# A change to a kernel

A Trainium2 kernel in Tile. Each change is traced through the code before it is run; then its result is given, and at the end why.

## The reference

~~~python
import jax, jax.numpy as jnp
from jax import lax
import numpy as np
D_MODEL = 1024
BATCH = 1
SEQ = 512
DEPTH = 1
CHUNK = 64
HEAD_DIM = 64
N_HEADS_A = 8
N_HEADS_B = 8
WIDTH_A = N_HEADS_A * HEAD_DIM
WIDTH_B = N_HEADS_B * HEAD_DIM
LEFT_CHUNKS = 8
BAND = (LEFT_CHUNKS + 1) * CHUNK
MAX_REL = 128
N_REL = 2 * MAX_REL + 1
SB_BLOCK = 128
N_EXPERTS = 16
N_GROUPS = 4
EXPERTS_PER_GROUP = N_EXPERTS // N_GROUPS
TOP_K = 2
D_EXPERT = 512
ALPHA = (2 * DEPTH) ** 0.25
BETA_INIT = (8 * DEPTH) ** -0.25
LN_EPS = 1e-5
SPLIT_A = 3 * WIDTH_A
SPLIT_B = SPLIT_A + 3 * WIDTH_B
PROJ_COLS = SPLIT_B + 2 * D_MODEL
kernel_name = "hybrid_chunked_relpos_stickbreaking_grouped_moe_deepnorm"
def layer_norm(x, g, b):
    xf = x.astype(jnp.float32)
    mu = jnp.mean(xf, axis=-1, keepdims=True)
    var = jnp.mean(jnp.square(xf - mu), axis=-1, keepdims=True)
    return ((xf - mu) * lax.rsqrt(var + LN_EPS)).astype(x.dtype) * g + b
def chunked_relpos_attention(q, k, v, rel_bias):
    b, h, s, dh = q.shape
    n_chunks = s // CHUNK
    pad = LEFT_CHUNKS * CHUNK
    k_pad = jnp.pad(k, ((0, 0), (0, 0), (pad, 0), (0, 0)))
    v_pad = jnp.pad(v, ((0, 0), (0, 0), (pad, 0), (0, 0)))
    q_chunks = q.reshape(b, h, n_chunks, CHUNK, dh).transpose(2, 0, 1, 3, 4)
    qi = jnp.arange(CHUNK)[:, None]
    kj = jnp.arange(BAND)[None, :]
    dist = pad + qi - kj
    rel_idx = jnp.clip(dist, -MAX_REL, MAX_REL) + MAX_REL
    bias = rel_bias[:, rel_idx].astype(jnp.float32)
    scale = dh ** -0.5
    def one_chunk(args):
        c, qc = args
        start = c * CHUNK
        kb = lax.dynamic_slice_in_dim(k_pad, start, BAND, axis=2)
        vb = lax.dynamic_slice_in_dim(v_pad, start, BAND, axis=2)
        scores = jnp.einsum('bhqd,bhkd->bhqk', qc, kb).astype(jnp.float32) * scale + bias
        valid = (kj + start - pad) >= 0
        scores = jnp.where(valid[None, None], scores, -jnp.inf)
        p = jax.nn.softmax(scores, axis=-1).astype(v.dtype)
        return jnp.einsum('bhqk,bhkd->bhqd', p, vb)
    out = lax.map(one_chunk, (jnp.arange(n_chunks), q_chunks))
    return out.transpose(1, 2, 0, 3, 4).reshape(b, h, s, dh)
def stick_breaking_attention(q, k, v):
    b, h, s, dh = q.shape
    n_blocks = s // SB_BLOCK
    scale = dh ** -0.5
    q_blocks = q.reshape(b, h, n_blocks, SB_BLOCK, dh).transpose(2, 0, 1, 3, 4)
    key_pos = jnp.arange(s)
    def one_block(args):
        blk, qb = args
        q_pos = blk * SB_BLOCK + jnp.arange(SB_BLOCK)
        z = jnp.einsum('bhqd,bhkd->bhqk', qb, k).astype(jnp.float32) * scale
        before = (key_pos[None, :] < q_pos[:, None])[None, None]
        log_beta = jax.nn.log_sigmoid(z)
        log_keep = jnp.where(before, jax.nn.log_sigmoid(-z), 0.0)
        suffix = lax.cumsum(log_keep, axis=3, reverse=True) - log_keep
        a = jnp.where(before, jnp.exp(log_beta + suffix), 0.0).astype(v.dtype)
        return jnp.einsum('bhqk,bhkd->bhqd', a, v)
    out = lax.map(one_block, (jnp.arange(n_blocks), q_blocks))
    return out.transpose(1, 2, 0, 3, 4).reshape(b, h, s, dh)
def hybrid_mixer(x, w_in, rel_bias, w_up_a, w_up_b, w_out):
    b, s, _ = x.shape
    proj = x @ w_in
    qkv_a, qkv_b, gate_logits = jnp.split(proj, [SPLIT_A, SPLIT_B], axis=-1)
    def to_heads(t, n):
        return t.reshape(b, s, 3, n, HEAD_DIM).transpose(2, 0, 3, 1, 4)
    qa, ka, va = to_heads(qkv_a, N_HEADS_A)
    qb, kb, vb = to_heads(qkv_b, N_HEADS_B)
    ya = chunked_relpos_attention(qa, ka, va, rel_bias)
    yb = stick_breaking_attention(qb, kb, vb)
    ya = ya.transpose(0, 2, 1, 3).reshape(b, s, WIDTH_A) @ w_up_a
    yb = yb.transpose(0, 2, 1, 3).reshape(b, s, WIDTH_B) @ w_up_b
    gate_a, gate_b = jnp.split(jax.nn.sigmoid(gate_logits), 2, axis=-1)
    return (gate_a * ya + gate_b * yb) @ w_out
def grouped_top2_moe(x, w_router, b_router, w_gate, w_up, w_down):
    b, s, d = x.shape
    x2d = x.reshape(b * s, d)
    logits = x2d.astype(jnp.float32) @ w_router.astype(jnp.float32) + b_router.astype(jnp.float32)
    probs = jax.nn.softmax(logits, axis=-1)
    grouped = probs.reshape(-1, N_GROUPS, EXPERTS_PER_GROUP)
    group_idx = jnp.argmax(jnp.max(grouped, axis=-1), axis=-1)
    in_group = jnp.take_along_axis(grouped, group_idx[:, None, None], axis=1)[:, 0]
    top_w, top_i = lax.top_k(in_group, TOP_K)
    top_w = top_w / jnp.sum(top_w, axis=-1, keepdims=True)
    expert_id = group_idx[:, None] * EXPERTS_PER_GROUP + top_i
    combine = jnp.sum(jax.nn.one_hot(expert_id, N_EXPERTS, dtype=jnp.float32) * top_w[..., None], axis=1)
    combine = combine.astype(x.dtype)
    out = jnp.zeros_like(x2d)
    for e in range(N_EXPERTS):
        hdn = jax.nn.silu(x2d @ w_gate[e]) * (x2d @ w_up[e])
        out = out + combine[:, e:e + 1] * (hdn @ w_down[e])
    return out.reshape(b, s, d)
def setup_inputs(seed: int = 0) -> dict:
    key = jax.random.key(seed)
    ks = jax.random.split(key, 16)
    f32 = jnp.float32
    col_scale = np.ones((PROJ_COLS,), np.float32)
    col_scale[2 * WIDTH_A:3 * WIDTH_A] = BETA_INIT
    col_scale[SPLIT_A + 2 * WIDTH_B:SPLIT_B] = BETA_INIT
    x = jax.random.normal(ks[0], (BATCH, SEQ, D_MODEL), f32)
    w_in = jax.random.normal(ks[1], (DEPTH, D_MODEL, PROJ_COLS), f32) * D_MODEL ** -0.5 * jnp.asarray(col_scale)
    rel_bias = jax.random.normal(ks[2], (DEPTH, N_HEADS_A, N_REL), f32) * 0.1
    w_up_a = jax.random.normal(ks[3], (DEPTH, WIDTH_A, D_MODEL), f32) * WIDTH_A ** -0.5 * BETA_INIT
    w_up_b = jax.random.normal(ks[4], (DEPTH, WIDTH_B, D_MODEL), f32) * WIDTH_B ** -0.5 * BETA_INIT
    w_out = jax.random.normal(ks[5], (DEPTH, D_MODEL, D_MODEL), f32) * D_MODEL ** -0.5 * BETA_INIT
    ln1_g = 1.0 + 0.02 * jax.random.normal(ks[6], (DEPTH, D_MODEL), f32)
    ln1_b = 0.02 * jax.random.normal(ks[7], (DEPTH, D_MODEL), f32)
    w_router = jax.random.normal(ks[8], (D_MODEL, N_EXPERTS), f32) * D_MODEL ** -0.5
    b_router = 0.01 * jax.random.normal(ks[9], (N_EXPERTS,), f32)
    w_gate = jax.random.normal(ks[10], (DEPTH, N_EXPERTS, D_MODEL, D_EXPERT), f32) * D_MODEL ** -0.5 * BETA_INIT
    w_up = jax.random.normal(ks[11], (DEPTH, N_EXPERTS, D_MODEL, D_EXPERT), f32) * D_MODEL ** -0.5 * BETA_INIT
    w_down = jax.random.normal(ks[12], (DEPTH, N_EXPERTS, D_EXPERT, D_MODEL), f32) * D_EXPERT ** -0.5 * BETA_INIT
    ln2_g = 1.0 + 0.02 * jax.random.normal(ks[13], (DEPTH, D_MODEL), f32)
    ln2_b = 0.02 * jax.random.normal(ks[14], (DEPTH, D_MODEL), f32)
    return {"x": x, "w_in": w_in, "rel_bias": rel_bias, "w_up_a": w_up_a, "w_up_b": w_up_b,
            "w_out": w_out, "ln1_g": ln1_g, "ln1_b": ln1_b, "w_router": w_router,
            "b_router": b_router, "w_gate": w_gate, "w_up": w_up, "w_down": w_down,
            "ln2_g": ln2_g, "ln2_b": ln2_b}
def reference(x, w_in, rel_bias, w_up_a, w_up_b, w_out, ln1_g, ln1_b, w_router,
              b_router, w_gate, w_up, w_down, ln2_g, ln2_b):
    for l in range(DEPTH):
        mixed = hybrid_mixer(x, w_in[l], rel_bias[l], w_up_a[l], w_up_b[l], w_out[l])
        x = layer_norm(ALPHA * x + mixed, ln1_g[l], ln1_b[l])
        ffn = grouped_top2_moe(x, w_router, b_router, w_gate[l], w_up[l], w_down[l])
        x = layer_norm(ALPHA * x + ffn, ln2_g[l], ln2_b[l])
    return x
_drawn_inputs = setup_inputs
def setup_inputs(seed=0):
    import zlib
    import numpy as np
    out = dict(_drawn_inputs(seed))
    spreads = {}
    factors = {'rel_bias': 8.0, 'w_up_a': 4.006, 'b_router': 16.346, 'ln2_g': 7.529, 'ln2_b': 7.885}
    for name, (base, spread) in spreads.items():
        noise = np.random.default_rng([zlib.crc32(name.encode()), seed]).standard_normal(out[name].shape)
        drawn = base * np.exp(spread * noise) if base else spread * noise
        out[name] = __import__('jax').numpy.asarray(drawn.astype(out[name].dtype))
    for name, factor in factors.items():
        out[name] = (out[name] * factor).astype(out[name].dtype)
    return out
~~~

## The kernel

This version passes the check below. Parts that the changes do not touch are left out, as marked.

~~~python
from contextlib import ExitStack
import concourse.bass as bass
import concourse.tile as tile
from concourse import mybir
from concourse._compat import with_exitstack
F32 = mybir.dt.float32
F32R = mybir.dt.float32r
BF = mybir.dt.bfloat16
I32 = mybir.dt.int32
AF = mybir.ActivationFunctionType
OP = mybir.AluOpType
AX = mybir.AxisListType
P = 128
S = 512
D = 1024
KT = D // P
NT = S // P
HD = 64
NE = 16
DE = 512
CAP = 128
ALPHA = 2.0 ** 0.25
EPS = 1e-5
SCALE = HD ** -0.5
NEG = -1.0e30
BIG = 16384
HUGE = 2.0 ** 100
NG = 8
NRAW = 22
NRAW3 = 11
AHEAD = 4
RAW1 = 2
EARLY = 2
RING = 4
NXG = 2
LASTP = 180
WARM = 8
NWO1 = 2
@with_exitstack
def kernel_body(ctx: ExitStack, tc: tile.TileContext, xT, x, wq, wv, relr, wupa, wupb, wout,
                      ln1g, ln1b, wrt, brt, gbc, wg, wu, wd, ln2g, ln2b, out):
    nc = tc.nc
    PSUM = bass.MemoryType.PSUM
    def sb(name, bufs=1, side="left"):
        return tc.tile_pool(name=name, bufs=bufs, side=side, reuse_waits="tile")
    def ps(name):
        return tc.tile_pool(name=name, bufs=1, space=PSUM, reuse_waits="tile")
    const = ctx.enter_context(sb("const"))
    ring = ctx.enter_context(sb("ring"))
    dram = ctx.enter_context(tc.tile_pool(name="dram", bufs=1, space=bass.MemoryType.DRAM))
    ctx.enter_context(nc.allow_non_contiguous_dma(reason="row layouts"))
    x1d = dram.tile([S, D], F32, name="x1d")
    accd = dram.tile([S, D], F32, name="accd")
    jp = const.tile([P, P], I32, name="jp")
    nc.gpsimd.iota(jp, pattern=[[1, P]], base=0, channel_multiplier=-1)
    ident = const.tile([P, P], F32, name="ident")
    nc.vector.tensor_scalar(ident, jp, 0.0, None, op0=OP.is_equal)
    identb = const.tile([P, P], BF, name="identb")
    nc.vector.tensor_scalar(identb, jp, 0.0, None, op0=OP.is_equal)
    sbmask = const.tile([P, P], BF, name="sbmask")
    nc.vector.tensor_scalar(sbmask, jp, 0.0, NEG, op0=OP.is_ge, op1=OP.mult)
    tri = const.tile([P, P], BF, name="tri")
    nc.vector.tensor_scalar(tri, jp, 0.0, None, op0=OP.is_gt)
    half = const.tile([P, 1], F32, name="half")
    nc.gpsimd.memset(half, 0.5)
    mhalf = const.tile([P, 1], F32, name="mhalf")
    nc.gpsimd.memset(mhalf, -0.5)
    ones = const.tile([P, P], BF, name="ones")
    nc.gpsimd.memset(ones, 1.0)
    onesf = const.tile([P, P], F32, name="onesf")
    nc.gpsimd.memset(onesf, 1.0)
    slots = const.tile([P, P], F32, name="slots")
    nc.gpsimd.iota(slots, pattern=[[1, P]], base=1, channel_multiplier=0,
                   allow_small_or_imprecise_dtypes=True)
    off4 = const.tile([P, NT], F32, name="off4")
    nc.gpsimd.iota(off4, pattern=[[-P, NT]], base=1, channel_multiplier=0,
                   allow_small_or_imprecise_dtypes=True)
    c16 = const.tile([P, NE], F32, name="c16")
    nc.gpsimd.iota(c16, pattern=[[-1, NE]], base=NE, channel_multiplier=0, allow_small_or_imprecise_dtypes=True)
    tokf = const.tile([P, NT, NE], F32, name="tokf")
    nc.gpsimd.iota(tokf, pattern=[[P, NT], [0, NE]], base=BIG, channel_multiplier=1,
                   allow_small_or_imprecise_dtypes=True)
    part = const.tile([P, 1], BF, name="part")
    nc.gpsimd.iota(part, pattern=[[0, 1]], base=0, channel_multiplier=1, allow_small_or_imprecise_dtypes=True)
    aux = const.tile([P, NT], BF, name="aux")
    nc.gpsimd.iota(aux, pattern=[[P, NT]], base=-BIG, channel_multiplier=0,
                   allow_small_or_imprecise_dtypes=True)
    wide = const.tile([P, 512], BF, name="wide")
    nc.vector.memset(wide, 1.0)
    ordered, pe_order = [False], [False]
    def ko(ins):
        pe = pe_order[0] and ins.ins.engine == mybir.EngineType.PE
        return tc.keep_in_program_order(ins) if ordered[0] or pe else ins
    def split_hi(raw, eng="a"):
        hi = ring.tile([P, 1024], F32R, name="whi", bufs=RING)
        lo = ring.tile([P, 1024], F32R, name="wlo", bufs=RING)
        if eng == "a":
            ko(nc.scalar.activation(hi, raw, AF.Copy))
        else:
            ko(nc.vector.tensor_copy(hi, raw))
        return raw, hi, lo
    def split_lo(raw, hi, lo, eng="v"):
        e = nc.vector if eng == "v" else nc.gpsimd
        ko(e.tensor_tensor(lo, raw, hi.bitcast(F32), op=OP.subtract))
        return hi, lo
    def split(raw, eng="a", leng="v"):
        return split_lo(*split_hi(raw, eng), leng)
    def split_w(src):
        raw = raw1.tile([P, 1024], F32, name="raw", bufs=RAW1)
        nc.sync.dma_start(raw, src)
        return split(raw)
    def busy(o, n):
        for _ in range(n):
            ko(nc.tensor.matmul(o, wide[:, :P], wide, start=True, stop=True))
    def mm3(o, ahi, alo, bhi, blo, start, stop):
        ko(nc.tensor.matmul(o, ahi, bhi, start=start, stop=False))
        ko(nc.tensor.matmul(o, ahi, blo, start=False, stop=False))
        ko(nc.tensor.matmul(o, alo, bhi, start=False, stop=stop))
# ... lines 119 to 127 left out
    at = e_at.enter_context(sb("at", side="right"))
    aps = e_at.enter_context(ps("aps"))
    xhi = xpool.tile([P, KT, S], F32R, name="xhi")
    xlo = xpool.tile([P, KT, S], F32R, name="xlo")
    VT = []
    OH = [opool.tile([P, 4, S], F32R, name=f"ohi{b}") for b in range(2)]
    OL = [opool.tile([P, 4, S], F32R, name=f"olo{b}") for b in range(2)]
    def load_x(c, first):
        raw = at.tile([P, 1024], F32, name="xr", bufs=2)
        if c == 0:
            w = raw1.tile([P, 1024], F32, name="raw", bufs=RAW1)
            hi = ring.tile([P, 1024], F32R, name="whi", bufs=RING)
            lo = ring.tile([P, 1024], F32R, name="wlo", bufs=RING)
# ... lines 141 to 143 left out
        for k, cs in enumerate(parts):
            n = 2 // len(parts)
            nc.sync.dma_start(raw[:, cs].rearrange("p (k t) -> p k t", k=n),
                              xT[(2 * c + k) * P:(2 * c + k + n) * P].rearrange("(k p) t -> p k t", p=P))
            if c == 0:
                nc.scalar.dma_start(w[:, cs], first[:, cs])
        for k in range(2):
            cs = slice(k * 512, (k + 1) * 512)
            nc.scalar.activation(xhi[:, 2 * c + k], raw[:, cs], AF.Copy)
            nc.vector.tensor_tensor(xlo[:, 2 * c + k], raw[:, cs], xhi[:, 2 * c + k].bitcast(F32), op=OP.subtract)
            if c == 0:
                nc.scalar.activation(hi[:, cs], w[:, cs], AF.Copy)
                nc.vector.tensor_tensor(lo[:, cs], w[:, cs], hi[:, cs].bitcast(F32), op=OP.subtract)
        return (hi, lo) if c == 0 else None
    def values(b):
        VT.append(at.tile([P, NT, 512], F32, name=f"v{b}"))
        acc = [aps.tile([P, 512], F32, name="s" if i < 2 else "tp", bufs=2) for i in range(NT)]
        for c in range(4):
            w = load_x(c, wv[b, c]) if b == 0 else None
            hi, lo = w or split_w(wv[b, c])
            for k in range(2):
                for i in range(NT):
                    kt = 2 * c + k
                    ts = slice(i * P, (i + 1) * P)
                    mm3(acc[i], xhi[:, kt, ts], xlo[:, kt, ts], hi[:, k * 512:(k + 1) * 512],
                        lo[:, k * 512:(k + 1) * 512], kt == 0, kt == KT - 1)
        for i in range(NT):
            nc.scalar.activation(VT[b][:, i], acc[i], AF.Copy)
    def project(col, done, psum=None):
        st = {}
        def step(kt):
            if kt == 0:
                st["w"] = split_w(wq[col])
                st["o"] = psum() if psum else aps.tile([P, S], F32, name="pj", bufs=3)
            hi, lo = st["w"]
            cs = slice(kt * P, (kt + 1) * P)
            mm3(st["o"], hi[:, cs], lo[:, cs], xhi[:, kt], xlo[:, kt], kt == 0, kt == KT - 1)
            if kt == KT - 1:
                done(st["o"])
        return [lambda kt=kt: step(kt) for kt in range(KT)]
    def qk_proj(b, pr):
        heads = [[], []]
        sgn = -SCALE if b == 0 else SCALE
        def q_done(pq):
            for h in range(2):
                hs = slice(h * HD, (h + 1) * HD)
                q = at.tile([P, S], F32R, name="q", bufs=4)
                nc.scalar.activation(q[0:HD], pq[hs], AF.Copy, scale=sgn)
                nc.vector.scalar_tensor_tensor(q[HD:P], pq[hs], sgn, q[0:HD].bitcast(F32),
                                               op0=OP.mult, op1=OP.subtract)
                heads[h].append(q)
        def k_done(pk):
            for h in range(2):
                hs = slice(h * HD, (h + 1) * HD)
                k1 = at.tile([P, S], F32R, name="k1", bufs=4)
                k2 = at.tile([P, S], F32R, name="k2", bufs=4)
                for z in range(2):
                    nc.scalar.activation(k1[z * HD:(z + 1) * HD], pk[hs], AF.Copy)
                for z in range(2):
                    nc.vector.tensor_tensor(k2[z * HD:(z + 1) * HD], pk[hs], k1[0:HD].bitcast(F32),
                                            op=OP.subtract)
                heads[h] += [k1, k2]
        return project(12 * b + pr, q_done), project(12 * b + 4 + pr, k_done), heads
    def scores(hd, i, mask):
        q, k1, k2 = hd
        n = (i + 1) * P
        nn = max(n, 256)
        s = aps.tile([P, S], F32, name="s", bufs=2)
        qs = q[:, i * P:(i + 1) * P]
        ko(nc.tensor.matmul(s[:, :nn], qs, k1[:, :nn], start=True, stop=False))
        ko(nc.tensor.matmul(s[:, :nn], qs, k2[:, :nn], start=False, stop=not mask))
        if mask:
            ko(nc.tensor.matmul(s[:, n - P:n], identb, sbmask, start=False, stop=True))
        return s
    class Head:
        def __init__(self, b, pr, h, hd):
            self.b, self.h, self.head, self.hd = b, h, 2 * pr + h, hd
            self.p, self.off = [], 0
        def S(self, i):
            (self.softmax if self.b == 0 else self.sticks)(i)
        def softmax(self, i):
            if i == 0:
                self.tb = at.tile([P, S], F32, name="bt", bufs=2)
# ... lines 227 to 229 left out
                self.st = at.tile([P, 3, NT], F32, name="st", bufs=2)
# ... lines 231 to 233 left out
            l = at.tile([P, S], F32, name="l", bufs=2)
            nc.vector.tensor_tensor_reduce(l[:, :n], s[:, :n], self.tb[:, S - n:], scale=1.0, scalar=-NEG,
                                           op0=OP.add, op1=OP.min, accum_out=st[:, 0, i:i + 1])
            p = at.tile([P, S], F32, name="p", bufs=6)
# ... lines 238 to 242 left out
        def sticks(self, i):
            n = (i + 1) * P
            s = scores(self.hd, i, True)
            kp = at.tile([P, S], F32, name="l", bufs=2)
            nc.scalar.activation(kp[:, :n], s[:, :n], AF.Sigmoid, scale=-1.0)
            bt = at.tile([P, S], F32, name="bt", bufs=2)
            nc.scalar.activation(bt[:, :n], s[:, :n], AF.Sigmoid)
            g = at.tile([P, S], F32, name="g", bufs=2)
            nc.vector.tensor_tensor_scan(g[:, :n][:, ::-1], kp[:, :n][:, ::-1], kp[:, :n][:, ::-1],
                                         1.0, op0=OP.mult, op1=OP.bypass)
            p = at.tile([P, S], F32, name="p", bufs=6)
# ... lines 254 to 256 left out
        def T(self, u):
            if u == 0:
                self.pT = at.tile([P, 1280], F32, name="pT", bufs=2)
            tp = aps.tile([P, S], F32, name="tp", bufs=2)
# ... lines 261 to 270 left out
        def V(self, pv):
            hs = slice(self.h * HD, (self.h + 1) * HD)
            cs = slice(self.head * HD, (self.head + 1) * HD)
            off = 0
            for j in range(NT):
                n = S - j * P
                ko(nc.tensor.matmul(pv[hs, j * P:], VT[self.b][:, j, cs], self.pT[:, off:off + n],
                                    start=j == 0, stop=j == NT - 1))
                off += n
    logits = []
    def gate(c, b, g, psum=None):
        def done(pg):
            if phase[0]:
                nc.scalar.activation(g, pg, AF.Sigmoid)
            else:
                nc.scalar.activation(g, pg, AF.Copy)
                logits.append(g)
        return project(24 + 8 * b + c, done, psum)
    early, queue, phase = {}, [], [0]
    for n in range(NG):
        c, b = divmod(n, 2)
        early[c, b] = gpool.tile([P, S], F32, name=f"ge{n}")
        queue += gate(c, b, early[c, b])
    def run(steps, n=KT):
        for f in steps[:n]:
            f()
        del steps[:n]
    pe_order[0] = True
    pairs = [(b, pr) for b in range(2) for pr in range(4)]
    busy(aps.tile([P, S], F32, name="pv", bufs=1), WARM)
# ... lines 301 to 306 left out
    def products(k):
        b, pr = pairs[k // 2]
        if k % 2 == 0:
            pvs.append(aps.tile([P, S], F32, name="pv", bufs=1))
        heads_[k].V(pvs[-1])
        if k % 2:
            nc.scalar.activation(OH[b][:, pr], pvs[-1], AF.Copy)
            nc.vector.tensor_tensor(OL[b][:, pr], pvs[-1], OH[b][:, pr].bitcast(F32), op=OP.subtract)
    pvs = []
    for k in range(2 * len(pairs)):
# ... lines 317 to 321 left out
        H = Head(b, pr, k % 2, heads[k % 2])
        if k % 2 == 0:
            nxt = None
            if k // 2 + 1 < len(pairs):
                Q, K, nxt = qk_proj(*pairs[k // 2 + 1])
                F = [Q, K]
            else:
                F = [queue, queue]
# ... lines 330 to 355 left out
    products(14)
    run(queue, 2)
    H.T(1)
    run(queue, 2)
    H.T(2)
    run(queue, 3)
    products(15)
    run(queue, len(queue))
    pe_order[0] = False
    e_at.close()
    e_m = ExitStack()
    keep = ctx.enter_context(sb("keep"))
    raw3 = ctx.enter_context(sb("raw3"))
    x1p = e_m.enter_context(sb("x1"))
    mp = e_m.enter_context(sb("m"))
    mps = e_m.enter_context(ps("mps"))
    xn = [raw3.tile([P, D], F32, name=f"raw{NRAW + 8 + i}") for i in range(NT - 1)]
    xn.append(x1p.tile([P, D], F32, name="xn"))
    lnw = x1p.tile([P, 2, D], F32, name="lnw")
    nc.scalar.dma_start(lnw[:, 0], ln1g.to_broadcast([P, D]))
    nc.scalar.dma_start(lnw[:, 1], ln1b.to_broadcast([P, D]))
    wr = mp.tile([P, KT, NE], F32, name="wr")
    nc.scalar.dma_start(wr, wrt.rearrange("(k p) e -> p k e", p=P))
    gb = mp.tile([P, 2, KT], F32, name="gb")
    nc.scalar.dma_start(gb, gbc)
    br = mp.tile([1, NE], F32, name="br")
    nc.scalar.dma_start(br, brt)
    wrb = mp.tile([P, KT, NE], F32, name="wrb")
    nc.gpsimd.tensor_tensor(wrb, wr, gb[:, 1, :, None].to_broadcast([P, KT, NE]), op=OP.mult)
    nc.gpsimd.tensor_tensor(wr, wr, gb[:, 0, :, None].to_broadcast([P, KT, NE]), op=OP.mult)
    for i in range(NT):
        nc.scalar.dma_start(xn[i], x[i * P:(i + 1) * P])
    MH, ML = ([raw3.tile([P, KT, P], F32R, name=f"raw{NRAW + 2 * i + n}") for i in range(NT)] for n in range(2))
    rsum = mp.tile([P, 2, NE], F32, name="rsum")
    for k, t in enumerate((wr, wrb)):
        nc.vector.tensor_reduce(rsum[:, k], t.rearrange("p k e -> p e k"), axis=AX.X, op=OP.add)
    nc.vector.tensor_tensor(rsum[0:1, 1], rsum[0:1, 1], br, op=OP.add)
    pgb = mps.tile([P, 2, NE], F32, name="tx")
    nc.tensor.matmul(pgb, onesf, rsum, start=True, stop=True)
    gbw = mp.tile([P, 2, NE], F32, name="gbw")
    nc.vector.tensor_copy(gbw, pgb)
    wo = []
    for c2 in range(KT // 2):
        gates = {}
        for c in (2 * c2, 2 * c2 + 1):
            for b in range(2):
                if (c, b) in early:
                    g = early[c, b]
                else:
                    g = mp.tile([P, S], F32, name=f"g{b}", bufs=2)
                    run(gate(c, b, g, lambda: mps.tile([P, S], F32, name="a", bufs=3)))
                gates[c, b] = g
        for b, wup in enumerate((wupa, wupb)):
            hi, lo = split_w(wup[c2])
            for c in (2 * c2, 2 * c2 + 1):
                g = gates[c, b]
                pu = mps.tile([P, S], F32, name="a", bufs=3)
                for kt in range(4):
                    cs = slice(kt * 256 + (c % 2) * P, kt * 256 + (c % 2) * P + P)
                    mm3(pu, hi[:, cs], lo[:, cs], OH[b][:, kt], OL[b][:, kt], kt == 0, kt == 3)
                nc.vector.tensor_tensor(g, g, pu, op=OP.mult)
        if c2 == 3:
            wo = [split_w(wout[0, c]) for c in range(NWO1)]
        for c in (2 * c2, 2 * c2 + 1):
            m = gates[c, 0]
            nc.vector.tensor_tensor(m, m, gates[c, 1], op=OP.add)
            for i in range(NT):
                ts = slice(i * P, (i + 1) * P)
                nc.scalar.activation(MH[i][:, c], m[:, ts], AF.Copy)
                nc.vector.tensor_tensor(ML[i][:, c], m[:, ts], MH[i][:, c].bitcast(F32), op=OP.subtract)
    e_g.close()
    e_x.close()
    e_o.close()
    e_r1.close()
    rawp = ctx.enter_context(sb("raw2", side="right"))
    mp2 = e_m.enter_context(sb("m2"))
    loaded, nbig = [], [0]
    nwo = 8 - NWO1
    rota = [*range(nwo, NRAW), *range(nwo)]
    rota += [NRAW + n for n in (0, 1, 2, 3, 8, 4, 5, 6, 9, 7, 10)]
    def slot(n):
        return n if n < nwo else rota[(n - nwo) % len(rota)]
    def place(n, dt=F32):
        return (rawp if n < NRAW else raw3).tile([P, 1024], dt, name=f"raw{n}")
    def big(dt=F32):
        n = slot(nbig[0])
        nbig[0] += 1
        return place(n, dt)
    def load2(src):
        raw = big()
        nc.sync.dma_start(raw, src)
        return raw
    wo_raw = [load2(wout[c // 4, c % 4]) for c in range(NWO1, 8)]
    wo += [split(r) for r in wo_raw[:4 - NWO1]]
    stream = []
    for e in range(NE + 1):
        gu = [] if e == NE else [src[e, 2 * c * P:(2 * c + 2) * P].rearrange("(k p) f -> p k f", p=P)
                                 for c in range(4) for src in (wg, wu)]
        stream += gu[:AHEAD]
        if e:
            stream += [wd[e - 1, c * P:(c + 1) * P] for c in range(4)]
        stream += gu[AHEAD:]
    def prefetch(hold=False, queue=nc.sync):
        n = len(loaded)
        if n < len(stream):
            raw = big()
            if hold:
                ko(nc.gpsimd.memset(raw[0:1, 0:1], 0.0))
            o = raw if len(stream[n].shape) == 2 else raw.rearrange("p (k f) -> p k f", k=2)
            ko(queue.dma_start(o, stream[n]))
            loaded.append(raw)
    used = []
    def next_w(hi=False):
        n = len(used)
        k = n % 12
        if hi:
            used.append(n)
            return split_hi(loaded[n])
        pool = n < LASTP and k in (1, 4, 7, 10)
        r = split(loaded[n], "v" if k == 9 and n > 8 else "a", "g" if pool else "v")
        used.append(n)
        if n >= 4:
            prefetch()
        return r
    po = [mps.tile([P, 512], F32, name="o", bufs=4) for _ in range(NT)]
    for c in range(4):
        hi, lo = wo[c]
        for i in range(NT):
            for k in range(2):
                kt = 2 * c + k
                ts = slice(i * P, (i + 1) * P)
                ws = slice(k * 512, (k + 1) * 512)
                mm3(po[i], MH[i][:, kt], ML[i][:, kt], hi[:, ws], lo[:, ws], kt == 0, kt == KT - 1)
    stt = [mp.tile([P, 2, 6], F32, name=f"lnst{i}") for i in range(NT)]
    def residual(i, hf, po):
        hs = slice(hf * 512, (hf + 1) * 512)
        ko(nc.vector.scalar_tensor_tensor(xn[i][:, hs], xn[i][:, hs], ALPHA, po, op0=OP.mult, op1=OP.add))
        ko(nc.vector.bn_stats(stt[i][:, hf], xn[i][:, hs]))
    for i in range(NT):
        residual(i, 0, po[i])
    wo = [split(r) for r in wo_raw[4 - NWO1:]]
    for _ in range(NRAW):
        prefetch()
    def small(name, dt=F32):
        return mp.tile([P, NT, NE], dt, name=name)
    oh1, oh2, lofs = small("oh1"), small("oh2"), small("lofs")
    lg = keep.tile([P, NT, NE], F32, name="lg")
    mb = keep.tile([P, NT, NE], BF, name="mb")
    pos = keep.tile([P, NT, NE], F32, name="pos")
    vmax = keep.tile([P, NT], F32, name="vmax")
    rs = keep.tile([P, NT], F32, name="rs")
    idx = keep.tile([P, NE], I32, name="idx")
    lp = mps.tile([P, 2, NT, NE], F32, name="tx")
    mvs = []
    def bc(t, n):
        return t[:, :, None].to_broadcast([P, NT, n])
    xts = {}
    def router_t(i, hf):
        tp = mps.tile([P, 512], F32, name="a", bufs=3)
        for k in range(4):
            kt = 4 * hf + k
            ko(nc.tensor.transpose(tp[:, k * P:(k + 1) * P], xn[i][:, kt * P:(kt + 1) * P], ident))
        xt = xts[i, hf] = mp.tile([P, 512], F32, name=f"g{hf}", bufs=2)
        if hf and i == NT - 1:
            for cs in (slice(0, 256), slice(256, 512)):
                ko(nc.scalar.activation(xt[:, cs], tp[:, cs], AF.Copy))
        else:
            ko(nc.scalar.activation(xt, tp, AF.Copy))
    def router_m(i, hf):
        for k in range(4):
            ko(nc.tensor.matmul(lp[:, hf, i], xts[i, hf][:, k * P:(k + 1) * P], wr[:, 4 * hf + k],
                                start=k == 0, stop=k == 3))
    def norm_stats(i):
        mv = mp.tile([P, 4], F32, name="lnmv", bufs=4)
        mvs.append(mv)
        ko(nc.vector.bn_aggr(mv[:, 0:2], stt[i].rearrange("p a b -> p (a b)")))
        ko(nc.vector.tensor_scalar(mv[:, 1:2], mv[:, 1:2], EPS, None, op0=OP.add))
        ko(nc.gpsimd.tensor_tensor(mv[:, 2:3], mv[:, 1:2], half, op=OP.pow))
        ko(nc.gpsimd.tensor_tensor(rs[:, i:i + 1], mv[:, 1:2], mhalf, op=OP.pow))
    def offset_mean(i):
        ko(nc.vector.scalar_tensor_tensor(lofs[:, i], gbw[:, 0], mvs[i][:, 0:1], lp[:, 0, i],
                                          op0=OP.mult, op1=OP.subtract))
    def offsets(i):
        ko(nc.vector.scalar_tensor_tensor(lofs[:, i], gbw[:, 1], mvs[i][:, 2:3], lofs[:, i],
                                          op0=OP.mult, op1=OP.subtract))
    x1s = []
    def norm(i):
        mv = mvs[i]
        ko(nc.vector.scalar_tensor_tensor(mv[:, 3:4], mv[:, 0:1], -1.0, rs[:, i:i + 1], op0=OP.mult, op1=OP.mult))
        ko(nc.scalar.activation(xn[i], xn[i], AF.Identity, bias=mv[:, 3:4], scale=rs[:, i:i + 1]))
        for k, op in enumerate((OP.mult, OP.add)):
            for hs in (h0, h1):
                ko(nc.gpsimd.tensor_tensor(xn[i][:, hs], xn[i][:, hs], lnw[:, k, hs], op=op))
    def store(d, i, hs=slice(0, D)):
        ko(nc.sync.dma_start(d[i * P:(i + 1) * P, hs], x1s[i][:, hs]))
    def first_max(src, v, oh, scale, known=False):
        if not known:
            ko(nc.vector.tensor_reduce(v, src, axis=AX.X, op=OP.max))
        en = mp.tile([P, NE], F32, name="en", bufs=2)
        ko(nc.vector.scalar_tensor_tensor(en, src, v, c16, op0=OP.is_equal, op1=OP.mult))
        k = mp.tile([P, 1], F32, name="kk", bufs=2)
        ko(nc.vector.tensor_reduce(k, en, axis=AX.X, op=OP.max))
        ko(nc.vector.tensor_scalar(oh, en, k, scale, op0=OP.is_equal, op1=OP.mult))
    pp = mps.tile([P, NT, NE], F32, name="o", bufs=4)
    def route(i):
        ko(nc.vector.tensor_tensor_reduce(lg[:, i], lp[:, 1, i], lofs[:, i], scale=1.0, scalar=NEG,
                                          op0=OP.add, op1=OP.max, accum_out=vmax[:, i:i + 1]))
        first_max(lg[:, i], vmax[:, i:i + 1], oh1[:, i], HUGE, True)
        gm = mp.tile([P, 4], F32, name="gm", bufs=2)
        o4 = oh1[:, i].rearrange("p (g e) -> p g e", g=4)
        ko(nc.vector.tensor_reduce(gm, o4, axis=AX.X, op=OP.max))
        u = mp.tile([P, NE], F32, name="u", bufs=2)
        ko(nc.vector.tensor_tensor(u, lg[:, i], oh1[:, i], op=OP.subtract))
        q = mp.tile([P, NE], F32, name="q2", bufs=2)
        ko(nc.vector.scalar_tensor_tensor(q.rearrange("p (g e) -> p g e", g=4),
                                          gm[:, :, None].to_broadcast([P, 4, 4]), -HUGE,
                                          u.rearrange("p (g e) -> p g e", g=4), op0=OP.add, op1=OP.add))
        v2 = mp.tile([P, 1], F32, name="v2", bufs=2)
        first_max(q, v2, oh2[:, i], 1.0)
        ko(nc.vector.scalar_tensor_tensor(mb[:, i], oh1[:, i], 1.0 / HUGE, oh2[:, i], op0=OP.mult, op1=OP.add))
    def positions(i):
        ko(nc.tensor.matmul(pp[:, i], tri, mb[:, i], start=True, stop=i == 0))
        for j in range(i):
            ko(nc.tensor.matmul(pp[:, i], ones, mb[:, j], start=False, stop=j == i - 1))
        ko(nc.vector.scalar_tensor_tensor(pos[:, i], pp[:, i], 1.0, mb[:, i], op0=OP.add, op1=OP.mult))
    def slot_onehot(e, oh=None, a=0, b=NT):
        if oh is None:
            oh = keep.tile([P, NT, P], BF, name="oh", bufs=2)
        ko(nc.vector.tensor_tensor(oh[:, a:b], slots[:, None, :].to_broadcast([P, b - a, P]),
                                   pos[:, a:b, e:e + 1].to_broadcast([P, b - a, P]), op=OP.is_equal))
        return oh
    def slot_rows(e, oh, pi):
        for i in range(NT):
            ko(nc.tensor.matmul(pi, oh[:, i], part, start=i == 0, stop=False))
            ko(nc.tensor.matmul(pi, oh[:, i], aux[:, i:i + 1], start=False, stop=i == NT - 1))
    def slot_tables(a, b, ohs, psum, tag):
        n = 3 if ohs else 5
        pi = psum.tile([P, b - a, n], F32, **tag)
        for e in range(a, b):
            oh = ohs[e] if ohs else lateoh
            for i in range(NT):
                ko(nc.tensor.matmul(pi[:, e - a], oh[:, i], wp[:, i, e, :n], start=i == 0, stop=i == NT - 1))
        if not ohs:
            rows = keep.tile([P, b - a, 1], F32, name="rows")
            ko(nc.vector.tensor_reduce(rows, pi[:, :, 3:5], axis=AX.X, op=OP.add))
            ko(nc.vector.tensor_scalar(idx[:, a:b], rows[:, :, 0], float(BIG), None, op0=OP.add))
        ko(nc.vector.tensor_reduce(wsl[:, a:b], pi[:, :, 0:3], axis=AX.X, op=OP.add))
    lateoh = None
    p2 = {}
    def out_proj(i, a, b):
        ts = slice(i * P, (i + 1) * P)
        if a == 0:
            p2[i] = mps.tile([P, 512], F32, name="o", bufs=4)
        for kt in range(a, b):
            hi, lo = wo[kt // 2]
            ws = slice((kt % 2) * 512, (kt % 2 + 1) * 512)
            mm3(p2[i], MH[i][:, kt], ML[i][:, kt], hi[:, ws], lo[:, ws], kt == 0, kt == KT - 1)
        if b == KT:
            residual(i, 1, p2[i])
    ordered[0] = True
    h0, h1 = slice(0, 512), slice(512, D)
    for i in range(NT):
        x1s.append(mp2.tile([P, D], F32, name="x1o") if i == NT - 1 else xn[i])
        out_proj(i, 0, 2)
        if i == 0:
            router_t(0, 0)
        else:
            router_t(i - 1, 1)
            norm(i - 1)
            store(x1d, i - 1)
            if i < 3:
                store(accd, i - 1)
        out_proj(i, 2, 3)
        if i == 0:
            router_m(0, 0)
            router_t(1, 0)
        else:
            router_m(i - 1, 1)
            offset_mean(i - 1)
            offsets(i - 1)
            route(i - 1)
        out_proj(i, 3, 5)
        if i == 0:
            router_m(1, 0)
            router_t(2, 0)
        elif i == 1:
            router_t(3, 0)
        out_proj(i, 5, 7)
        if i < 2:
            router_m(2 + i, 0)
        out_proj(i, 7, KT)
        norm_stats(i)
        if 0 < i < NT - 1:
            positions(i - 1)
        if i == 2:
            ohs = [slot_onehot(e, None, 0, 2) for e in range(2)]
        if i < NT - 1:
            for n in range(EARLY + (i == 1)):
                prefetch()
        else:
            prefetch(queue=nc.scalar)
            prefetch()
    router_t(3, 1)
    offset_mean(3)
    for hs in (h0, h1):
        ko(nc.vector.scalar_tensor_tensor(x1s[3][:, hs], xn[3][:, hs], mvs[3][:, 0:1], lnw[:, 0, hs],
                                          op0=OP.subtract, op1=OP.mult))
    router_m(3, 1)
    positions(2)
    for hs in (h0, h1):
        ko(nc.scalar.activation(x1s[3][:, hs], x1s[3][:, hs], AF.Copy, scale=rs[:, 3:4]))
        ko(nc.gpsimd.tensor_tensor(x1s[3][:, hs], x1s[3][:, hs], lnw[:, 1, hs], op=OP.add))
    for hs in (h0, h1):
        store(x1d, 3, hs)
    store(accd, 2)
    offsets(3)
    route(3)
    positions(3)
    xgb = [keep.tile([P, D], F32, name=f"xg{j}") for j in range(NXG)]
    for t in xgb:
        nc.gpsimd.memset(t, 0.0)
    def gather(e):
        ko(nc.gpsimd.indirect_dma_start(
            out=xgb[e % NXG], out_offset=None, in_=x1d,
            in_offset=bass.IndirectOffsetOnAxis(ap=idx[:, e:e + 1], axis=0),
            bounds_check=S - 1, oob_is_err=False))
    pis = []
    for e in range(2):
        slot_onehot(e, ohs[e], 2, 4)
        pis.append(mps.tile([P, 1], F32, name="o", bufs=4))
        slot_rows(e, ohs[e], pis[e])
    for e in range(2):
        ko(nc.vector.tensor_scalar(idx[:, e:e + 1], pis[e], float(BIG), None, op0=OP.add))
        gather(e)
    pre = [next_w(hi=True) for _ in range(4)]
    prefetch(True)
    store(accd, 3)
    pr = keep.tile([P, NT, NE], F32, name="pr")
    ko(nc.vector.tensor_tensor(pr, lg, bc(vmax, NE), op=OP.subtract))
    ko(nc.vector.tensor_tensor(pr, pr, bc(rs, NE), op=OP.mult))
    ko(nc.scalar.activation(pr, pr, AF.Exp))
    pc = mps.tile([P, NE], F32, name="o", bufs=4)
    for i in range(NT):
        ko(nc.tensor.matmul(pc, ones, mb[:, i], start=i == 0, stop=i == NT - 1))
    ci = keep.tile([P, 1], I32, name="ci")
    cm = mp.tile([P, 1], F32, name="cm")
    for n in range(2):
        split_lo(*pre[n], "v")
    ko(nc.vector.tensor_reduce(cm, pc, axis=AX.X, op=OP.max))
    ko(nc.vector.tensor_copy(ci, cm))
    e_m.close()
    ep = ctx.enter_context(sb("ep"))
    eps_ = ctx.enter_context(ps("eps"))
    for n in range(NRAW3 - NT * EARLY):
        prefetch(n == 0)
    for n in range(2, 4):
        split_lo(*pre[n], "g")
    cnt = nc.values_load(ci[0:1, 0:1], min_val=0, max_val=S)
    wet = keep.tile([P, NE, NT], F32, name="wet")
    wp = keep.tile([P, NT, NE, 5], BF, name="wp")
    nc.gpsimd.tensor_copy(wp[:, :, :, 3], part[:, None, :].to_broadcast([P, NT, NE]))
    nc.gpsimd.tensor_copy(wp[:, :, :, 4], bc(aux, NE))
    wsl = keep.tile([P, NE], F32, name="wsl")
    def token_weights():
        sm = ep.tile([P, NT, 1], F32, name="sm")
        rest = wet.rearrange("p e t -> p t e")
        for k, out in enumerate((pr, rest)):
            ko(nc.vector.tensor_reduce(sm, pr, axis=AX.X, op=OP.add))
            ko(nc.vector.reciprocal(sm, sm))
            ko(nc.vector.scalar_tensor_tensor(out, pr, (1.0, 1.0 / ALPHA)[k], sm.to_broadcast([P, NT, NE]),
                                              op0=OP.mult, op1=OP.mult))
            if k == 0:
                ko(nc.vector.tensor_tensor(pr, pr, mb, op=OP.mult))
        for k in range(3):
            ko(nc.vector.tensor_copy(wp[:, :, :, k], rest))
            if k < 2:
                new = ep.tile([P, NT, NE], F32, name=f"rest{k}")
                ko(nc.vector.tensor_tensor(new, rest, wp[:, :, :, k], op=OP.subtract))
                rest = new
    xgt = {}
    def transpose_x(e, hf):
        gh, gl = xgt[e, hf] = [ep.tile([P, 4, P], F32R, name=n, bufs=3) for n in ("gh", "gl")]
        xg = xgb[e % NXG]
        tp = eps_.tile([P, 512], F32, name="tx")
        for k in range(4):
            kt = 4 * hf + k
            ko(nc.tensor.transpose(tp[:, k * P:(k + 1) * P], xg[:, kt * P:(kt + 1) * P], ident))
        t3_ = tp.rearrange("p (k t) -> p k t", k=4)
        ko(nc.scalar.activation(gh, t3_, AF.Copy))
        ko(nc.vector.tensor_tensor(gl, t3_, gh.bitcast(F32), op=OP.subtract))
    def weights():
        return pre.pop(0)[-2:]
    def ahead():
        if len(used) < len(stream) and len(pre) < RING - 1:
            pre.append(next_w())
    def down(e, hh, hl):
        py = [eps_.tile([P, 512], F32, name=f"py{j}") for j in range(2)]
        def mm(c, hf, hi, lo):
            ws = slice(hf * 512, (hf + 1) * 512)
            mm3(py[hf], hh[:, c], hl[:, c], hi[:, ws], lo[:, ws], c == 0, c == 3)
        if e == NE - 1:
            yh, yl = big(F32R), big(F32R)
            w4 = []
            for hf in range(2):
                for c in range(4):
                    if hf == 0:
                        w4.append(weights())
                    mm(c, hf, *w4[c])
                    if hf == 0:
                        ahead()
                ws = slice(hf * 512, (hf + 1) * 512)
                ko(nc.scalar.activation(yh[:, ws], py[hf], AF.Copy))
                ko(nc.vector.tensor_tensor(yl[:, ws], py[hf], yh[:, ws].bitcast(F32), op=OP.subtract))
            return yh, yl
        for c in range(4):
            if e + 2 < NE and c in (0, 2):
                transpose_x(e + 2, c // 2)
            hi, lo = weights()
            for hf in range(2):
                mm(c, hf, hi, lo)
            ahead()
        y = ep.tile([P, D], F32, name="y")
        for hf in range(2):
            ko(nc.scalar.activation(y[:, hf * 512:(hf + 1) * 512], py[hf], AF.Copy))
# ... lines 780 to 782 left out
    def general():
        names = [slot(nbig[0] + n) for n in range(6)]
        nbig[0] += 6
        def at_(n, shape=None):
            t = place(names[n])
            return t if shape is None else t[:, :shape[0] * shape[1]].rearrange("p (k t) -> p k t", k=shape[0])
        with tc.If(cnt > CAP):
            ov = ep.tile([P, NT, NE], F32, name="ov")
            nc.vector.tensor_scalar(ov, pos, float(CAP), -float(BIG), op0=OP.is_gt, op1=OP.mult)
            nc.vector.tensor_tensor(ov, ov, tokf, op=OP.add)
            oi = ep.tile([P, NE, NT], I32, name="oi")
            nc.vector.tensor_copy(oi.rearrange("p e t -> p t e"), ov)
            oid = dram.tile([P, NE, NT], I32, name="oid")
            nc.gpsimd.dma_start(oid, oi)
            wed = dram.tile([P, NE, NT], F32, name="wed")
            nc.gpsimd.dma_start(wed, wet)
            with tc.For_i(0, NE, 1) as ei:
                oe = ep.tile([P, 1, NT], I32, name="oe")
                nc.gpsimd.dma_start(oe, oid[:, bass.ds(ei, 1)])
                we = ep.tile([P, 1, NT], F32, name="we")
                nc.gpsimd.dma_start(we, wed[:, bass.ds(ei, 1)])
                for i in range(NT):
# ... lines 805 to 807 left out
                    for hf in range(2):
                        tp = eps_.tile([P, 512], F32, name="tx")
# ... lines 810 to 813 left out
                    gu = [eps_.tile([P, DE], F32, name=f"py{j}") for j in range(2)]
# ... lines 815 to 825 left out
                    tp = eps_.tile([P, 512], F32, name="tx")
# ... lines 827 to 831 left out
                    for hf in range(2):
                        yp = eps_.tile([P, 512], F32, name="th")
# ... lines 834 to 847 left out
    def hidden_t(h):
        tp = eps_.tile([P, 512], F32, name="th")
        for k in range(4):
            ko(nc.tensor.transpose(tp[:, k * P:(k + 1) * P], h[:, k * P:(k + 1) * P], ident))
        hh = ep.tile([P, 4, P], F32R, name="hh")
        hl = ep.tile([P, 4, P], F32R, name="hl")
        t3_ = tp.rearrange("p (k t) -> p k t", k=4)
        ko(nc.scalar.activation(hh, t3_, AF.Copy))
        ko(nc.vector.tensor_tensor(hl, t3_, hh.bitcast(F32), op=OP.subtract))
        return hh, hl
    lnw2, base = [], []
    def final_loads():
        for src in (ln2g, ln2b):
            lnw2.append(big())
            nc.sync.dma_start(lnw2[-1], src.to_broadcast([P, D]))
        gid = ep.tile([P, NT + 1], F32, name="gid")
        ko(nc.vector.tensor_copy(gid[:, NT:], idx[:, NE - 1:]))
        ko(nc.vector.tensor_scalar(gid[:, :NT], off4, gid[:, NT:], None, op0=OP.add))
        for i in range(NT):
            ko(nc.vector.tensor_scalar(sel[:, i * P:(i + 1) * P], slots, gid[:, i:i + 1], None, op0=OP.is_equal))
    def final_base():
        for i in range(NT):
            base.append(big())
            nc.sync.dma_start(base[i], accd[i * P:(i + 1) * P])
    sel = ep.tile([P, S], F32R, name="sel")
    transpose_x(0, 0)
    for e in range(NE):
        pgu = [eps_.tile([P, DE], F32, name=n, bufs=2) for n in ("pg", "pu")]
        for c in range(8):
            if c == 2 and e:
                hid = hidden_t(h)
            if e == 0 and c in (2, 4, 6):
                transpose_x(c // 4, c // 2 % 2 if c < 4 else c // 2 % 2)
            if c == AHEAD and e:
                down(e - 1, *hid)
            late = e + 3 < NE
            if e == 0 and c == 1:
                token_weights()
            if e == 0 and c == 3:
                slot_tables(0, 2, ohs, eps_, dict(name="th"))
                lateoh = slot_onehot(2)
            if e == 0 and c == 5:
                slot_tables(2, 3, {}, eps_, dict(name="th"))
            if c == 6 and late:
                slot_tables(e + 3, e + 4, {}, eps_, dict(name="th"))
            hi, lo = weights()
            gh, gl = xgt[e, c // 4]
            for k in range(2):
                kt = c // 2 * 2 + k
                ws = slice(k * 512, (k + 1) * 512)
                mm3(pgu[c % 2], gh[:, kt % 4], gl[:, kt % 4], hi[:, ws], lo[:, ws], kt == 0, kt == KT - 1)
            if c == 7:
                h = ep.tile([P, DE], F32, name="h")
                ko(nc.scalar.activation(h, pgu[0], AF.Silu))
                ko(nc.vector.scalar_tensor_tensor(h, pgu[1], wsl[:, e:e + 1], h, op0=OP.mult, op1=OP.mult))
            ahead()
            if e == NE - 1 and c == 1:
                final_loads()
            if c == (3 if e else 5) and late:
                lateoh = slot_onehot(e + 3)
            if c == (3 if e else 5) and e + 2 < NE:
                gather(e + 2)
            if e == NE - 1 and c == 5:
                ordered[0] = False
                general()
                ordered[0] = True
                final_base()
    hid = hidden_t(h)
    yhl = down(NE - 1, *hid)
    pf, mvs, xos = {}, [], []
    def combine(i, hf):
        ws = slice(hf * 512, (hf + 1) * 512)
        pf[i, hf] = eps_.tile([P, 512], F32, name=("pg", "pu")[hf], bufs=2)
        for n in range(2):
            ko(nc.tensor.matmul(pf[i, hf], sel[:, i * P:(i + 1) * P], yhl[n][:, ws], start=n == 0, stop=n == 1))
    def norm_add(i, hf):
        ws = slice(hf * 512, (hf + 1) * 512)
        if hf == 0:
            mvs.append(ep.tile([P, 8], F32, name="mv", bufs=4))
        mv = mvs[i]
        ko(nc.vector.tensor_tensor_reduce(base[i][:, ws], pf[i, hf], base[i][:, ws], scale=1.0, scalar=0.0,
                                          op0=OP.add, op1=OP.add, accum_out=mv[:, hf:hf + 1]))
    def norm_square(i):
        mv = mvs[i]
        ko(nc.vector.tensor_scalar(mv[:, 2:3], mv[:, 0:1], mv[:, 1:2], -1.0 / D, op0=OP.add, op1=OP.mult))
        sq = big()
        for hf in range(2):
            ws = slice(hf * 512, (hf + 1) * 512)
            ko(nc.scalar.activation(sq[:, ws], base[i][:, ws], AF.Square, bias=mv[:, 2:3],
                                    accum_out=mv[:, 3 + hf:4 + hf]))
    def norm_gain(i):
        xos.append(big())
        ko(nc.vector.scalar_tensor_tensor(xos[i], base[i], mvs[i][:, 2:3], lnw2[0], op0=OP.add, op1=OP.mult))
    def norm_dev(i):
        mv = mvs[i]
        ko(nc.vector.tensor_tensor(mv[:, 5:6], mv[:, 3:4], mv[:, 4:5], op=OP.add))
        ko(nc.vector.tensor_scalar(mv[:, 5:6], mv[:, 5:6], 1.0 / D, EPS / ALPHA ** 2, op0=OP.mult, op1=OP.add))
        ko(nc.gpsimd.tensor_tensor(mv[:, 6:7], mv[:, 5:6], mhalf, op=OP.pow))
        ko(nc.scalar.activation(xos[i], xos[i], AF.Copy, scale=mv[:, 6:7]))
    def norm_out(i):
        xo = xos[i]
        for hf in range(2):
            ws = slice(hf * 512, (hf + 1) * 512)
            ko((nc.gpsimd if i < 2 else nc.vector).tensor_tensor(xo[:, ws], xo[:, ws], lnw2[1][:, ws], op=OP.add))
        nc.sync.dma_start(out[i * P:(i + 1) * P], xo)
# ... lines 953 to 984 left out
def kernel(x, w_in, rel_bias, w_up_a, w_up_b, w_out, ln1_g, ln1_b, w_router, b_router,
# ... lines 986 to 997 left out
    def up(a):
        return c(a[0].reshape(4, P, 4, 256).transpose(2, 1, 0, 3)).reshape(4, P, 1024)
# ... lines 1000 to 1009 left out
    for name, a in host.items():
        arrays[f"in_{name}_dram"] = a
        args.append(nc.dram_tensor(f"in_{name}_dram", a.shape, mybir.dt.from_np(a.dtype),
                                   kind="ExternalInput").ap())
    args.append(nc.dram_tensor("out_0_dram", (S, D), F32, kind="ExternalOutput").ap())
    with tile.TileContext(nc, schedule_with_timeline_sim=True) as tc:
        kernel_body(tc, *args)
    r = run_bass_kernel_spmd(nc, [arrays], core_ids=[0])
    return r.results[0]["out_0_dram"].reshape(1, S, D)
~~~

## The check

Each version is built for the chip and then run in the instruction-level simulator with its race detector on. The run must end, and the outputs must be finite and agree with the reference within bounds. A version can fail by a data race, a semaphore race, a deadlock, NaN or inf, wrong values, a read of memory that it has not written, or a refusal by the build. The simulator fills memory that was never written with NaN and refuses most reads of bytes that still belong to an earlier tile. Tile gives a tile its slot at its first write; tiles of one tag take their slots in the order in which the code first writes them, while other ready work may be reordered; a deadlock over slots is found when the kernel is built.

## Change 1, to the kernel above

~~~diff
--- before.py
+++ after.py
@@ -429,6 +429,7 @@
     e_r1.close()
     rawp = ctx.enter_context(sb("raw2", side="right"))
     mp2 = e_m.enter_context(sb("m2"))
+    xgb = [keep.tile([P, D], F32, name=f"xg{j}") for j in range(NXG)]
     loaded, nbig = [], [0]
     nwo = 8 - NWO1
     rota = [*range(nwo, NRAW), *range(nwo)]
@@ -458,7 +459,7 @@
     def prefetch(hold=False, queue=nc.sync):
         n = len(loaded)
         if n < len(stream):
-            raw = big()
+            raw = big() if n >= NXG else xgb[n]
             if hold:
                 ko(nc.gpsimd.memset(raw[0:1, 0:1], 0.0))
             o = raw if len(stream[n].shape) == 2 else raw.rearrange("p (k f) -> p k f", k=2)
@@ -471,8 +472,8 @@
         if hi:
             used.append(n)
             return split_hi(loaded[n])
-        pool = n < LASTP and k in (1, 4, 7, 10)
-        r = split(loaded[n], "v" if k == 9 and n > 8 else "a", "g" if pool else "v")
+        pool = n < LASTP and k in (2, 5, 9)
+        r = split(loaded[n], "v" if k == 3 and n > 8 else "a", "g" if pool else "v")
         used.append(n)
         if n >= 4:
             prefetch()
@@ -494,7 +495,7 @@
     for i in range(NT):
         residual(i, 0, po[i])
     wo = [split(r) for r in wo_raw[4 - NWO1:]]
-    for _ in range(NRAW):
+    for _ in range(NRAW + NXG):
         prefetch()
     def small(name, dt=F32):
         return mp.tile([P, NT, NE], dt, name=name)
@@ -671,9 +672,6 @@
     offsets(3)
     route(3)
     positions(3)
-    xgb = [keep.tile([P, D], F32, name=f"xg{j}") for j in range(NXG)]
-    for t in xgb:
-        nc.gpsimd.memset(t, 0.0)
     def gather(e):
         ko(nc.gpsimd.indirect_dma_start(
             out=xgb[e % NXG], out_offset=None, in_=x1d,
~~~

### Trace

1. The hunks, in order.
 - Hunk 1 creates the two `xg0`/`xg1` tiles ([128, 1024] F32, pool `keep`) before the stream starts.
 - Hunk 2 makes `prefetch` use `xgb[n]` for n = 0, 1 and `big()` from n = 2.
 - Hunk 3 changes which `k = n % 12` split on GpSimd (2, 5, 9 for 1, 4, 7, 10) and moves the VectorE `hi` copy from k = 9 to k = 3.
 - Hunk 4 raises the first prefetch burst from 22 to 24.
 - Hunk 5 deletes the late `xgb` creation and its two zero memsets.

2. Space. The same two 4 KiB tiles of `keep` were already written before `e_m.close()`, so both versions have them live together with `m`, `m2` and `x1`. The pool has the same tags and shapes. No growth follows.

3. The first burst. With 24 calls, n = 0 and 1 go to `xgb[0]` and `xgb[1]`, and n = 2..23 take 22 `big()` tiles, namely big 6..27 after the six `load2` tiles. The old burst took the same big 6..27. The view `raw.rearrange("p (k f) -> p k f", k=2)` suits a [128, 1024] tile, and `stream[0]`, `stream[1]` are `wg[0]`, `wu[0]` rows 0..255. Each DMA fills its whole tile.

4. Do the deleted memsets leave unwritten rows for `transpose_x`? `gather(e)` has `bounds_check=S - 1, oob_is_err=False`, so an empty slot (index 0 + 16384) is not written. Its row now keeps weight numbers from the stream DMA, which are finite. In expert 0, `h` is multiplied by `wsl[:, e:e + 1]`, which is 0 for an empty slot, so such a row contributes 0. NaN does not come from here.

5. Who reads `xgb[0]` as weights, and when? `loaded[0]` is `xgb[0]` and `loaded[1]` is `xgb[1]`. The first call of `next_w` is `pre = [next_w(hi=True) for _ in range(4)]`; `used` is empty until then. Above that line stands the loop `for e in range(2):` with `gather(e)`. The program order for `xgb[0]` is therefore:
 - stream DMA of `wg[0]` rows 0..255;
 - `gather(0)`, which writes x1 rows into it;
 - `split_hi(loaded[0])`, which reads it;
 - `split_lo(*pre[0], "v")`, which reads it again.

6. Could the split be scheduled before the gather and save the weights? Tracked dependencies follow the written order: the gather is the write before the read, so the ScalarE copy waits for the gather's completion. Reordering of ready work cannot turn this read-after-write around. The value read is x1 in every filled slot. The same holds for `xgb[1]`, gathered with expert 1's tokens and then split as `wu[0]`.

7. Effect. For expert 0, c = 0 and c = 1 use `weights()` from `pre[0]` and `pre[1]`. The rows of gate and up weights for d_model 0..255 are x1 rows of tokens in experts 0 and 1 wherever a slot is filled. The true weights have a spread near 1/32 times 0.59, while x1 is near 1. Products over 256 such rows swamp both `pgu` sums for every token of expert 0. Silu and the products remain finite. The final combine adds this to those tokens' rows, and the layer norm rescales each row around a wrong direction. The error is far above rounding for any token routed to expert 0.

8. Slot reuse with the shifted count. Before `e_m.close()` the bursts give 2+3+2 in the loop, 2 in the last trip and 1 with hold, ending at big 37. The three later calls take big 38, 39, 40. Big 39 and 40 reuse the slots of big 6 and 7, now `loaded[2]` and `loaded[3]`, whose `split_lo(..., "g")` is written after these DMAs. Does that close a cycle? Only n == 0 (big 38) has the GpSimd memset; big 39 and 40 wait on the sync queue for GpSimd. The two GpSimd subtractions read only raw data and the ScalarE `hi`, neither of which waits for these DMAs. The chain ends. In the middle, `next_w` for n = 4 prefetches big 41, reusing `loaded[4]`, split just above it.

9. The end of the stream: 192 entries in all, so the last prefetch comes two calls earlier and `big()` is used twice less; `general`, `final_loads` and `final_base` shift by two tags. Parts of `general` and `down` are left out and are not judged.

10. Engines in hunk 3. A GpSimd subtract of SBUF F32 operands and a VectorE copy are both legal; the PSUM rule of the Trainium skill ("PSUM — Partial Sum Buffer") is not touched, since every operand is in SBUF. The arithmetic is unchanged.

11. Weighing. The overwritten weights of steps 5 to 7 occur on every schedule, are ordered by dependencies so no race is reported, and stay finite. The slot shift is the only other candidate and closes no cycle. The forecast is wrong values.

Verdict before the run: it gives wrong values (chance of passing: 3 in 100).

### Result

The version gave wrong values.

~~~text
output 0 (1, 512, 1024): relative error 4.365e-01 (under 2e-2 is asked for); farthest at (0, 493, 298): -16.948707580566406 for 29.012664794921875
~~~

## Trying a fix

Steps 5 to 7 found it. The relative error 4.365e-01 and the -16.9487 for 29.0127 at (0, 493, 298) fit `gather(0)` and `gather(1)` overwriting `loaded[0]` and `loaded[1]` before `split_hi` and `split_lo`. Both reads of each tile have to precede its gather.

~~~diff
--- before.py
+++ after.py
@@ -683,8 +683,10 @@
         pis.append(mps.tile([P, 1], F32, name="o", bufs=4))
         slot_rows(e, ohs[e], pis[e])
+    pre = [next_w(hi=True) for _ in range(4)]
+    for n in range(2):
+        split_lo(*pre[n], "v")
     for e in range(2):
         ko(nc.vector.tensor_scalar(idx[:, e:e + 1], pis[e], float(BIG), None, op0=OP.add))
         gather(e)
-    pre = [next_w(hi=True) for _ in range(4)]
     prefetch(True)
     store(accd, 3)
@@ -698,6 +700,4 @@
     ci = keep.tile([P, 1], I32, name="ci")
     cm = mp.tile([P, 1], F32, name="cm")
-    for n in range(2):
-        split_lo(*pre[n], "v")
     ko(nc.vector.tensor_reduce(cm, pc, axis=AX.X, op=OP.max))
     ko(nc.vector.tensor_copy(ci, cm))
~~~

Each gather now follows the ScalarE copy and the VectorE subtraction that read its tile, so both see the streamed weights. The last readers of the earlier `whi` and `wlo` tiles, the `out_proj` matmuls, are written above, and neither split needs a gather, so no cycle is seen. Tile counts and the order within each tag stay. The main risk left is a second fault hidden by the wrong values, such as the shifted reuse of `loaded[2]` and `loaded[3]`; it looks small. Chance of passing: 90 in 100.

The patched version passed the check.

The pass confirms that the split reads had to precede the gathers; it does not test the moved lines one by one, and the patched version was not run on a chip. The patch cures the fault and keeps every hunk of the change. It gives up the freedom of both gathers to be issued before the splits of these tiles: each now waits for both reads of its tile. Placing each `split_lo` just before its own `gather(e)` would order the reads as well.

## Why change 1 failed

The rule comes from the code: a read gets the last write written before it, and Tile's tracking keeps that order, which is why no race is reported. In the passing kernel the streamed weights lay in `big()` tiles, apart from `xgb`, so the late `split_lo` pair was harmless there. A chip would compute the same wrong numbers, since the ordered program itself destroys the weights; not run there.

The trace in hindsight. The forecast was right, and by the real cause. Step 5 decided it by putting `gather(0)` between the weight DMA and `split_hi(loaded[0])`; step 6 showed that scheduling cannot reverse this. The recount agrees: big 6 to 27 in the burst, 28 to 36 in the loop, 37 with hold, 38 to 40 after. With a rota of 33, big 39, 40 and 41 reuse the slots of big 6, 7 and 8, that is `loaded[2]`, `loaded[3]` and `loaded[4]`. The stream has 16 × 12 = 192 entries. The pass of the patched version, which keeps the slot shift of steps 8 and 9 and goes without the memsets of step 4, settles those doubts for the check. Step 9 left the omitted parts of `general` and `down` unjudged. One sentence of step 7 is wrong about the path: the final `combine` adds only `yhl`, the output of expert 15. The `y` of expert 0 leaves `down` through lines that are left out, and the sums in `accd` come back through `base`. The wrong weights of expert 0 are not affected by this.

To carry over. When prefetched data is lodged in a buffer that has a later owner, list every read of the borrowed data, both the high and the low half of a split, and check that each is written before the owner's first write; dependency tracking keeps a wrong written order faithfully.
